# A change to a kernel

A Trainium2 kernel in raw Bass. Each change is traced through the code before it is run; then its result is given, and at the end why.

## The inputs

From the reference program:

~~~python
D_MODEL = 1024
BATCH = 1
SEQ = 256
DEPTH = 2
N_MIXERS = 2
N_META = 16
GRID_W = 64
NA_KH = 8
NA_KW = 16
NA_HEADS = 16
NA_HEAD_DIM = D_MODEL // NA_HEADS
DA_HEADS = 8
DA_HEAD_DIM = D_MODEL // (2 * DA_HEADS)
T5_BUCKETS = 32
T5_MAX_DIST = 128
Q_BLOCK = 128
D_FF = int(math.ceil(8 * D_MODEL / 3 / 128)) * 128
FFN_RES = 0.5
RMS_EPS = 1e-6
N_A_LAYERS = (DEPTH + 1) // 2
N_B_LAYERS = DEPTH // 2
DEPTH_2 = 1
MIX_WIDTH = D_MODEL
ATT_HEADS = 8
ATT_HEAD_DIM = 64
ATT_W = ATT_HEADS * ATT_HEAD_DIM
ROPE_DIM = ATT_HEAD_DIM // 4
ROPE_THETA = 500000.0
MOBA_BLOCK = 256
MOBA_TOPK = 3
Q_BLOCK_2 = 64
MLSTM_HEADS = 4
MLSTM_QK_DIM = 64
MLSTM_V_DIM = 128
ML_QK_W = MLSTM_HEADS * MLSTM_QK_DIM
ML_V_W = MLSTM_HEADS * MLSTM_V_DIM
MLSTM_CHUNK = 64
D_FF_2 = 4 * D_MODEL
EPS = 1e-6
IN_SPLITS = (ATT_W, ATT_W, ATT_W, ML_QK_W, ML_QK_W, ML_V_W, ML_V_W, MLSTM_HEADS, MLSTM_HEADS)
IN_WIDTH = 3 * ATT_W + 2 * ML_QK_W + 2 * ML_V_W + 2 * MLSTM_HEADS
_drawn_inputs = setup_inputs
def setup_inputs(seed=0):
    out = dict(first_inputs(seed))
    for name, value in second_inputs(seed + 1).items():
        if name != "x":
            out[name + "_2"] = value
    return out
def setup_inputs(seed=0):
    import zlib
    import numpy as np
    out = dict(_drawn_inputs(seed))
    spreads = {}
    factors = {'da_subln_g': 3.53,
     'g_mix_pre_2': 3.539,
     'b_igate_2': 64.0,
     'g_mlstm_out_2': 74.02,
     'g_mix_post_2': 16.738,
     'g_mlp_pre_2': 54.027,
     'g_mlp_post_2': 80.216}
    for name, (base, spread) in spreads.items():
        noise = np.random.default_rng([zlib.crc32(name.encode()), seed]).standard_normal(out[name].shape)
        drawn = base * np.exp(spread * noise) if base else spread * noise
        out[name] = __import__('jax').numpy.asarray(drawn.astype(out[name].dtype))
    for name, factor in factors.items():
        out[name] = (out[name] * factor).astype(out[name].dtype)
    return out
~~~

## The kernel

This version passes the check below. Parts that the changes do not touch are left out, as marked.

~~~python
import math
from contextlib import ExitStack
import numpy as np
import concourse.bass as bass
from concourse import mybir
ALU = mybir.AluOpType
ACT = mybir.ActivationFunctionType
AX_X = mybir.AxisListType.X
F32 = mybir.dt.float32
F32R = mybir.dt.float32r
I32 = mybir.dt.int32
P = 128
D = 1024
DC = D // P
NX = 256
NM = 16
NT = NX + NM
FF = 2816
FC = FF // P
FF2 = 4096
EPS = 1e-6
SCALE = 0.125
GRID_W, GRID_H, NA_KH, NA_KW = 64, 4, 8, 16
# ... lines 24 to 30 left out
SLOTS = 4
# ... lines 32 to 35 left out
G_NA_BQKV = 96
G_NA_BO = 120
# ... lines 38 to 42 left out
G_SUBLN = 164
G_COLS = 165
# ... lines 45 to 49 left out
NA, DA, MIX, MLP = 1, 4, 6, 7
# ... lines 51 to 60 left out
SPLIT_IN, SPLIT_HEADS = split_counts()
class Phase:
    def __init__(self, panel, group, panels, groups):
        self.p0, self.a0, self.panels, self.groups = panel, group, panels, groups
# ... lines 65 to 78 left out
PHASES = phases()
# ... lines 80 to 93 left out
def program(nc, A, out):
    with ExitStack() as ctx:
# ... lines 96 to 99 left out
        def sb(name, shape, dt=F32, at=None):
            cur = cursor if at is None else at
            t = nc.alloc_sbuf_tensor_at(name, shape, dt, offset=cur[0])
            cur[0] += (4 * int(np.prod(shape[1:])) + 63) // 64 * 64
            return t
# ... lines 105 to 109 left out
        x_hi = sb("x_hi", [P, DC, NT], F32R)
        x_lo_at = cursor[0]
        x_lo = sb("x_lo", [P, DC, NT], F32R)
# ... lines 113 to 119 left out
        rstd = sb("rstd", [P, 2, NT])
        sd = sb("sd", [P, NT])
        floor = sb("floor", [P, NT])
        gains = sb("gains", [P, G_COLS])
        ident = sb("ident", [P, P])
        ones = sb("ones", [P, P])
        eps = sb("eps", [P, 2])
# ... lines 127 to 133 left out
        stat = sb("stat", [P, 4, 16])
# ... lines 135 to 137 left out
        bias_at = region + 2 * FC * NT * 4
# ... lines 139 to 151 left out
        c = [x_lo_at]
        cosined = sb("cosined", [P, DC, NX], F32, c)
        c = [x_hi_at]
        ml_num = sb("ml_num", [P, 4, 2, P + 2], F32, c)
        c = [x_hi_at]
# ... lines 157 to 165 stand in the diff
        c = [region + 2 * (FF2 // P) * NX * 4]
        out_rows = sb("out_rows", [P, 2, D], F32, c)
        scaled_rows = sb("scaled_rows", [P, 2, D], F32, c)
        assert c[0] <= end
        c = [y_at]
        gain_wide = sb("gain_wide", [P, D], F32, c)
        assert c[0] <= z_at
        c = [sq_at]
        squares = sb("squares", [P, 512], F32, c)
# ... lines 175 to 178 left out
        meta_in = sb("meta_in", [16, NM], F32, c)
        bands = sb("bands", [16, BANDS], F32, c)
        assert c[0] <= z_at
        c = [end]
        line = sb("line", [8, 2 * NT - 1 - NM], F32, c)
        assert c[0] <= nc.sbuf_usable_end
        c = [region]
# ... lines 186 to 195 stand in the diff
        c = [y_at]
        na_early = sb("na_early", [P, 4, NT], F32, c)
        c = [z_at]
        logits = sb("logits", [P, 2, NT], F32, c)
        probs = sb("probs", [P, 3, NT], F32, c)
        turned = sb("turned", [P, 2, 3 * P], F32, c)
# ... lines 202 to 238 left out
        acc = ctx.enter_context(nc.psum_tensor("acc", [P, 2, 2, 512], F32))
        aux = ctx.enter_context(nc.psum_tensor("aux", [P, 4, 512], F32))
        acc_flat = acc[:, :, :, :].rearrange("p a b n -> p (a b) n")
# ... lines 242 to 249 left out
        panel_used = sem("panel_used")
        acc_free = sem("acc_free")
        x_hi_ready = sem("x_hi_ready")
        x_ready = sem("x_ready")
# ... lines 254 to 301 left out
        mixers = {}
        for k, tag in ((NA, "na"), (DA, "da"), (MIX, "mix")):
# ... lines 304 to 310 stand in the diff
        meta_scores = sem("meta_scores")
        meta_step = sem("meta_step")
        meta_exp = sem("meta_exp")
        meta_turn = sem("meta_turn")
        meta_copied = sem("meta_copied")
# ... lines 316 to 389 left out
        na_banks = [acc_flat[:, 0, :], acc_flat[:, 2, :]] + [aux[:, b, :] for b in (0, 1, 2, 3, 0, 1)]
        def out_bank(k, g):
            return acc[:, :, g % 2, :] if k == NA else acc[:, g % 2, :, :]
# ... lines 393 to 401 stand in the diff
            return 9 * (event // 2) + 4 * (event % 2)
        def banks(n, i, j):
# ... lines 404 to 408 left out
        def wait(eng, s, value):
            if isinstance(value, int) and value <= 0:
                return
            eng.wait_ge(s, value)
# ... lines 413 to 514 left out
        def _(pe):
# ... lines 516 to 538 left out
            def last_panel(k_, free, chunks, only, rhs_hi, rhs_lo):
# ... lines 540 to 545 left out
                for m in range(2):
                    for q, k in enumerate(chunks):
# ... lines 548 to 550 left out
                        mm = product(out_bank(k_, 1)[:, m, 0:tokens], w_hi[:, p % SLOTS, w], w_lo[:, p % SLOTS, w], rhs_hi[:, k, :],
                                     rhs_lo[:, k, :], only and q == 0, q == len(chunks) - 1)
                    mm.then_inc(panel_used if m else half_done, 1)
                sum_rest(k_, tokens)
            def first_panels(k_, tokens):
                n = 2 * k_
                ph = PHASES[n]
                for k in range(DC):
                    shared_chunk(n, SPLIT_IN[k_], tokens, k)
            def shared_chunk(n, base, tokens, k):
                    ph = PHASES[n]
                    pe.wait_ge(x_hi_ready, base + k + 1)
                    for j in range(2):
# ... lines 564 to 569 stand in the diff
                                nc.tensor.matmul(banks(n, 0, j)[:, m, 0:tokens], part[:, (ph.p0 + j) % SLOTS, w],
                                                 x_hi[:, k, 0:tokens], start=k == 0 and part is w_hi, stop=False)
                    pe.wait_ge(x_ready, base + k + 1)
                    for j in range(2):
                        for m in range(2):
                            w = slice(k * CW + m * P, k * CW + m * P + P)
                            mm = nc.tensor.matmul(banks(n, 0, j)[:, m, 0:tokens], w_hi[:, (ph.p0 + j) % SLOTS, w],
                                                  x_lo[:, k, 0:tokens], start=False, stop=k == DC - 1)
                        if k == DC - 1:
                            mm.then_inc(panel_used, 1)
# ... lines 580 to 664 left out
            def from_na_heads():
# ... lines 666 to 670 left out
                for c in range(8):
# ... lines 672 to 674 left out
                    pe.wait_ge(x_ready, SPLIT_HEADS[NA] + c + 1)
                    mm = chunk(out_bank(NA, 0)[:, :, 0:NT], slot, c, x_hi, x_lo, c, c == 0, c == 7)
                mm.then_inc(panel_used, 1)
                for j in (1, 2):
                    panel(n, 0, j, ph.a0 + j - 1, out_bank(NA, j), range(8), True, True, x_hi[:, :, 0:NT], x_lo[:, :, 0:NT],
                          lambda k: None)
                last_panel(NA, ph.a0 + 2, range(8), True, x_hi[:, :, 0:NT], x_lo[:, :, 0:NT])
# ... lines 682 to 693 stand in the diff
            def down(k_, units_before, rhs_hi, rhs_lo, parts, chunks_per_unit):
                n = 2 * k_ + 1
# ... lines 696 to 764 left out
            def keep_warm(bank, count):
                for _ in range(count):
                    nc.tensor.matmul(bank[:, 0:P], ones[:, :], ones[:, :], start=True, stop=True)
            def turn_values(k, b):
# ... lines 769 to 775 left out
                for c in (2 * b, 2 * b + 1):
# ... lines 777 to 781 left out
                    else:
                        pe.wait_ge(acc_free, ph.a0 + place + 1)
                    if b == 3 and c % 2 == 0:
                        pe.wait_ge(sd_ready, 2 * k + 1)
                    for t in range(2):
# ... lines 787 to 793 stand in the diff
                                                 proj[:, src, NX:NT], ident[:, :])
                    tr.then_inc(s["vm_turned"], 1)
            def mix_queries_turn(q):
                if q == 4:
                    pe.wait_ge(mixers[MIX]["v_copied"], 2)
                    pe.wait_ge(acc_free, PHASES[2 * MIX].a0 + 9)
                    rotate_chunk(0, aux[:, 0, 0:NX])
                    rotate_chunk(1, aux[:, 1, 0:NX])
            def mix_keys_turn(q):
# ... lines 803 to 924 left out
            def na_early_scores(q):
                s = mixers[NA]
                if q == 2:
                    pe.wait_ge(s["vm_copied"], 1)
                    pe.wait_ge(s["proj"], 9)
                    na_scores(0)
                if q == 6:
                    pe.wait_ge(s["logits"], 2)
                    na_scores(1)
            def da_scores(step):
# ... lines 935 to 949 stand in the diff
                def keys_turn(g):
                    pe.wait_ge(meta_gathered, 16 * g + 16)
                    for t in range(2):
                        tr = nc.tensor.transpose(aux[:, t, 3 * P:4 * P], gathered[:, g, t, :], ident[:, :])
                    tr.then_inc(keys_turned, 1)
                def blocks_add(g):
                    pe.wait_ge(keys_copied, g + 1)
                    pe.wait_ge(blocks_full, 16 * 16)
                    for t in range(2):
                        mm = nc.tensor.matmul(acc_flat[:, 2 * t + g, :], turned_meta[:, t, :], v_blocks[:, g, :],
                                              start=False, stop=True)
                    mm.then_inc(blocks_added, 1)
                for step in range(16 + 3):
# ... lines 963 to 989 left out
                    if 2 <= step <= 17:
                        pair = step - 2
                        pe.wait_ge(s["turned_copied"], pair + 1)
                        for u in (2 * pair, 2 * pair + 1):
                            v0, o = units[u][4], units[u][8]
                            for b in range(2):
                                w = 2 * P * (u % 2) + P * b
                                mm = nc.tensor.matmul(o, turned_pair[:, pair % 2, w:w + P], v_rows[:, b, v0:v0 + 64],
                                                      start=b == 0 and u % 16 in (0, 2), stop=False)
                        mm.then_inc(s["pv"], 1)
# ... lines 1000 to 1005 left out
                    if step == 17:
                        na_turn(2)
# ... lines 1008 to 1062 stand in the diff
            pe.wait_ge(in_full, 16 * 4)
            nc.tensor.transpose(aux[:, 3, 0:96], gain_rows[:, :], ident[0:96, 0:96])
            nc.tensor.transpose(aux[:, 3, 96:G_COLS], gain_rows2[:, :], ident[0:G_COLS - 96, 0:G_COLS - 96])\
                .then_inc(gains_turned, 1)
            for c in range(DC):
                if c % 4 == 0:
                    pe.wait_ge(x_full[c // 4], 16)
                wait(pe, h_ready, c - 2)
                bank = aux[:, c % 3, :]
# ... lines 1072 to 1075 left out
            def gates():
                pe.wait_ge(tail_step, 1)
                for c in range(DC):
                    mm = product(aux[0:36, 2, 0:NX], tail_hi[:, c, :], tail_lo[:, c, :],
                                 x_hi[:, c, 0:NX], x_lo[:, c, 0:NX], c == 0, c == DC - 1)
                mm.then_inc(gates_mm, 1)
            def rotate_chunk(c, bank):
                nc.tensor.matmul(bank[:, 0:NX], rotate[:, :], proj[:, c, 0:NX], start=True, stop=True)\
                    .then_inc(rope_mm, 1)
            ffns = [0, 2, 3, 5]
# ... lines 1086 to 1093 stand in the diff
                        if step == 2:
                            for hd in range(16):
                                q = slice(64 * (hd % 2), 64 * (hd % 2) + 64)
                                mm = nc.tensor.matmul(
                                    acc_flat[0:NM, 1 + 2 * (hd % 2), NM * (hd // 2):NM * (hd // 2) + NM],
                                    proj[q, hd // 2, NX:NT], proj[q, 8 + hd // 2, NX:NT], start=True, stop=True)
                            mm.then_inc(meta_scores, 1)
                        if step == 6:
                            pe.wait_ge(meta_step, 5)
                            for g in range(2):
                                tr = nc.tensor.transpose(acc_flat[:, 3, NM * g:NM * g + NM], meta_probs[:, 8 * g:8 * g + 8, :],
                                                         ident[0:NM, 0:NM])
                            tr.then_inc(meta_turn, 1)
                        if step == 8:
                            pe.wait_ge(meta_copied, 1)
                            pe.wait_ge(blocks_full, 16 * 16)
                            for g in range(2):
                                mm = nc.tensor.matmul(acc_flat[0:NM, 1 + 2 * g, :], meta_turned[:, g, :], v_blocks[:, g, :],
# ... lines 1112 to 1131 left out
        def _(act):
# ... lines 1133 to 1169 left out
            def load_table(func):
                wait(act, table_loaded, loads[0])
                nc.scalar.activation(warm[:, 1:2], warm[:, 0:1], func).then_inc(table_loaded, 1)
                loads[0] += 1
# ... lines 1174 to 1301 left out
            def na_exp(u):
# ... lines 1303 to 1306 left out
                    nc.scalar.activation(na_prob(u), logits[:, u % 2, :], ACT.Exp, scale=-1.0,
                                         bias=neg_max[:, u:u + 1], accum_out=row_sums[:, u:u + 1]).then_inc(s["probs"], 1)
            def da_exp(step):
                s = mixers[DA]
                for u in (2 * step, 2 * step + 1):
                    act.wait_ge(s["logits"], u + 1)
                    if u % 2 == 0:
                        wait(act, s["mixed"], step - 1)
                    nc.scalar.activation(da_probs[:, u % 4, :], logits[:, u % 2, :], ACT.Exp, scale=-1.0,
                                         bias=neg_max[:, u:u + 1], accum_out=row_sums[:, u:u + 1])\
                        .then_inc(s["probs"], 1)
# ... lines 1318 to 1340 stand in the diff
                src = aux[:, b, :].rearrange("p (c t n) -> p c t n", c=2, t=2)
                dst = v_rows[:, :, 2 * P * b:2 * P * b + 2 * P].rearrange("p t (c n) -> p c t n", c=2)
# ... lines 1343 to 1349 stand in the diff
                    nc.scalar.activation(v_meta[0:NM, :].rearrange("p (a n) -> p a n", a=2), aux[0:NM, 0:2, :],
                                         ACT.Copy).then_inc(s["vm_copied"], 1)
# ... lines 1352 to 1386 left out
            def split(n, i, j):
                if isinstance(i, int) and i == 0 and j < 2:
                    if n == 0 and j == 0:
                        high(n, 0, 2)
                        high(n, 0, 3)
                        deviation_in(0, NT)
                        load_table(ACT.Silu)
                    if n == 0 and j == 1:
                        tables_in()
                    if n > 0 and j == 0:
                        high(n, 0, 4)
                    return
                if n > 0 and isinstance(i, int) and (i, j) == (0, 2):
                    return
                high(n, i, j + 2)
# ... lines 1402 to 1404 left out
            for k in range(8):
# ... lines 1406 to 1408 left out
                if k in (NA, DA, MIX):
                    s = mixers[k]
                    def step(i, j):
# ... lines 1412 to 1417 left out
                        if (i, j) == (2, 2) and k != MIX:
                            load_table(ACT.Exp)
                        if k == MIX:
                            mix_part(i, j)
# ... lines 1422 to 1430 stand in the diff
                            for m in range(2):
                                col = (2 - i) * 8 + 2 * j + m
                                ins = nc.scalar.activation(
                                    proj[:, col, :], z[:, j % 2, 0, m, :], ACT.Identity,
                                    bias=gains[:, G_NA_BQKV + col:G_NA_BQKV + col + 1])
                            ins.then_inc(s["proj"], 1)
                    bodies(n, step)
                    if k == NA:
# ... lines 1439 to 1444 left out
                        for c in range(8):
                            if c == 2:
                                high(n, 2, 5)
                            act.wait_ge(s["o_turned"], c + 1)
                            nc.scalar.activation(x_hi[:, c, :], na_banks[c][:, 0:NT], ACT.Copy).then_inc(x_hi_ready, 1)
                        act.wait_ge(lam_step, 2)
# ... lines 1451 to 1462 stand in the diff
                            if c < 4:
                                act.wait_ge(s["o_turned"], q + 1)
# ... lines 1465 to 1468 left out
                            nc.scalar.activation(x_hi[:, c, 0:NX], src, ACT.Copy).then_inc(x_hi_ready, 1)
# ... lines 1470 to 1506 left out
        def _(dve):
# ... lines 1508 to 1517 left out
            def reciprocal(k, tokens):
                dve.wait_ge(sd_ready, 2 * k + 1)
                nc.vector.reciprocal(rstd[:, 0, 0:tokens], floor[:, 0:tokens]).then_inc(rstd_ready, 1)
                dve.wait_ge(rstd_ready, max(2 * k, 1))
# ... lines 1522 to 1594 left out
            def first_step(i, j):
                return isinstance(i, int) and i == 0 and j == 0
            def split(n, i, j):
                if isinstance(i, int) and i == 0 and j < 3:
                    if n == 0 and j == 0:
                        low(n, 0, 2)
                        low(n, 0, 3)
                    if j == (1 if n > 0 else 2):
                        low(n, 0, 4)
                    return
                low(n, i, j + 2)
# ... lines 1606 to 1799 left out
            def da_logits(u):
                s = mixers[DA]
                q, kk, bias = da_unit(u)
                dve.wait_ge(s["scores"], u + 1)
                wait(dve, s["probs"], u - 1)
                nc.vector.tensor_tensor_reduce(
                    out=logits[:, u % 2, :], in0=aux[:, u % 2, 0:NT], in1=bias, scale=-1.0,
                    scalar=3e38, op0=ALU.add, op1=ALU.min, accum_out=neg_max[:, u:u + 1]).then_inc(s["logits"], 1)
            def na_attention(between):
# ... lines 1809 to 1813 left out
                for pair in range(16 + 1):
# ... lines 1815 to 1820 left out
                    if pair >= 1:
                        v = pair - 1
                        dve.wait_ge(s["turned"], v + 1)
                        wait(dve, s["pv"], v - 1)
                        if v == 1:
# ... lines 1826 to 1832 stand in the diff
                    if part == 0:
                        dve.wait_ge(s["probs"], u + 2)
                        nc.vector.reciprocal(row_recip[:, u:u + 2], row_sums[:, u:u + 2]).then_inc(s["weighted"], 1)
                    else:
                        dve.wait_ge(s["weighted"], 2 * idx + 1)
                        nc.vector.scalar_tensor_tensor(
                            out=row_recip[:, u + 1:u + 2], in0=row_sums[:, u:u + 1], scalar=lam[:, 5:6],
                            in1=row_recip[:, u + 1:u + 2], op0=ALU.mult, op1=ALU.mult).then_inc(s["weighted"], 1)
                def mix(idx):
                    u = 2 * idx
                    dve.wait_ge(s["weighted"], 2 * idx + 2)
                    wait(dve, s["turned"], idx - 1)
# ... lines 1845 to 1863 stand in the diff
                units = slice(2 * first, 2 * first + 16)
                if 0 in tiles:
                    if k == NA:
                        dve.wait_ge(blocks_added, first // 8 + 1)
                    else:
                        dve.wait_ge(s["pv"], 2 * first + 16)
                    nc.vector.reciprocal(row_recip[:, units], row_sums[:, units]).then_inc(s["o_step"], 1)
                    dve.wait_ge(s["o_step"], first // 8 + 1)
# ... lines 1872 to 1874 left out
                for t in tiles:
                    bank = acc_flat[:, 2 * t + first // 8, :] if k == NA else acc_flat[:, 2 + t, :]
# ... lines 1877 to 2001 left out
            for k in range(8):
# ... lines 2003 to 2005 left out
                if k in (NA, DA, MIX):
                    s = mixers[k]
                    def step(i, j):
                        p, a = i * 4 + (ph.p0 + j), i * 4 + (ph.a0 + j)
                        queries = i == 2 and (k != MIX or j < 2)
                        if k == NA:
                            wait(dve, s["proj"], 4 * i + j - 1)
# ... lines 2013 to 2018 left out
                        if (i, j) == (2, 3) and k == NA:
                            dve.wait_ge(masked, 32)
# ... lines 2021 to 2031 stand in the diff
                            dve.wait_ge(cols_turned, 1)
                            nc.vector.tensor_copy(r_col[:, :, :].rearrange("p a b -> p (a b)"), aux[:, 2, 0:8])
                            nc.vector.tensor_copy(floor_col[:, :, :].rearrange("p a b -> p (a b)"), aux[:, 2, 8:16])\
# ... lines 2035 to 2047 stand in the diff
                        if k == MIX:
                            mix_part(i, j)
                    bodies(n, step)
                    if k == NA:
# ... lines 2052 to 2089 left out
                        for c in range(8):
# ... lines 2091 to 2094 left out
                            dve.wait_ge(x_hi_ready, SPLIT_HEADS[k] + c + 1)
                            nc.vector.tensor_tensor(x_lo[:, c, :], na_banks[c][:, 0:NT], x_hi[:, c, :].bitcast(F32),
                                                    ALU.subtract).then_inc(x_ready, 1)
                        dve.wait_ge(lam_exp, 1)
                        nc.vector.tensor_tensor(lam[:, 4:5], lam[:, 3:4], lam[:, 2:3], ALU.subtract).then_inc(lam_exp, 1)
# ... lines 2100 to 2121 stand in the diff
                        mix_gate(4)
                        mix_gate(5)
# ... lines 2124 to 2201 left out
        def _(pool):
# ... lines 2203 to 2211 left out
            for k in range(8):
# ... lines 2213 to 2215 left out
                if k == NA:
                    for u in range(32):
                        t, hd = u // 2 % 2, u // 4 * 2 + u % 2
                        pool.wait_ge(mixers[NA]["probs"], u + 1)
                        nc.gpsimd.tensor_copy(gathered[:, hd // 8, t, NM * (hd % 8):NM * (hd % 8) + NM],
                                              na_prob(u)[:, NX:NT]).then_inc(meta_gathered, 1)
# ... lines 2222 to 2229 stand in the diff
                    nc.gpsimd.memset(tail_lo[:, :, :].bitcast(F32), 0.0).then_inc(tail_hi_ready, 1)
                    pool.wait_ge(tail_hi_ready, 1)
# ... lines 2232 to 2234 left out
                    nc.gpsimd.tensor_tensor(tail_lo[:, :, 0:4], tail[:, :, 0:4], tail_hi[:, :, 0:4].bitcast(F32), ALU.subtract)
                    nc.gpsimd.tensor_tensor(tail_lo[:, :, 32:36], tail[:, :, 4:8], tail_hi[:, :, 32:36].bitcast(F32),
                                            ALU.subtract).then_inc(tail_step, 1)
# ... lines 2238 to 2260 left out
    first = np.clip(col - NA_KW // 2, 0, GRID_W - NA_KW)
# ... lines 2262 to 2272 left out
    for hd in range(4):
# ... lines 2274 to 2286 left out
def kernel(**inputs):
# ... lines 2288 to 2293 left out
    A = {name: nc.dram_tensor(f"in_{name}", a.shape, mybir.dt.from_np(a.dtype), kind="ExternalInput").ap()
# ... lines 2295 to 2299 left out
~~~

## The check

Each version is built for the chip and then run in the instruction-level simulator with its race detector on. The run must end, and the outputs must be finite and agree with the reference within bounds. A version can fail by a data race, a semaphore race, a deadlock, NaN or inf, wrong values, a read of memory that it has not written, or a refusal by the build. The simulator fills memory that was never written with NaN and refuses most reads of bytes that still belong to an earlier tile.

## Change 1, to the kernel above

~~~diff
--- before.py
+++ after.py
@@ -157,9 +157,6 @@
         na_probs = sb("na_probs", [P, 16, NT], F32, c)
         c = [sq_at]
         gathered = sb("gathered", [P, 2, 2, P], F32, c)
-        c = [x_lo_at]
-        da_mix = sb("da_mix", [P, 2, 3 * P], F32, c)
-        da_turned = sb("da_turned", [P, 2, 3 * P], F32, c)
         c = [z_at + 2 * NT * 4]
         da_probs = sb("da_probs", [P, 4, NT], F32, c)
         assert c[0] <= z_at + 8 * NT * 4
@@ -186,10 +183,15 @@
         proj = sb("proj", [P, 24, NT], F32, c)
         v_rows = sb("v_rows", [P, 2, D], F32, c)
         v_meta = sb("v_meta", [P, D], F32, c)
+        after_values = c[0]
         o_meta = sb("o_meta", [NM, D], F32, c)
         meta_probs = sb("meta_probs", [NM, 16, NM], F32, c)
         meta_turned = sb("meta_turned", [P, 2, NM], F32, c)
         v_blocks = sb("v_blocks", [P, 2, 512], F32, c)
+        assert c[0] <= bias_at
+        c = [after_values]
+        da_mix = sb("da_mix", [P, 2, 3 * P], F32, c)
+        da_turned = sb("da_turned", [P, 2, 3 * P], F32, c)
         assert c[0] <= bias_at
         c = [y_at]
         o_rows = sb("o_rows", [P, 2, D], F32, c)
@@ -304,7 +306,8 @@
             names = ["v_turned", "v_copied", "v_copied_act", "scores", "logits", "probs", "turned", "turned_copied", "pv",
                      "evicted", "o_step", "o_turned"]
             names += {NA: ["proj", "vm_turned", "vm_copied"],
-                      DA: ["vm_turned", "vm_copied", "stats", "weighted", "mixed", "sd"], MIX: []}[k]
+                      DA: ["vm_turned", "vm_copied", "stats", "weighted", "mixed", "sd", "rstd", "o_step_pool"],
+                      MIX: []}[k]
             mixers[k] = {n: sem(f"{tag}_{n}") for n in names}
         values_padded = sem("values_padded")
         mix_padded = sem("mix_padded")
@@ -393,9 +396,13 @@
         def na_prob(u):
             return na_early[:, u, :] if u < 4 else na_probs[:, u % 16, :]
         def da_unit(u):
-            t, hd, half = u // 16, u // 2 % 8, u % 2
+            t, hd, half = u // 2 % 2, u // 4, u % 2
             q = slice(64 * half, 64 * half + 64)
             return proj[q, hd, P * t:P * t + P], proj[q, 8 + hd, 0:NT], da_bias[:, hd, t, ::-1]
+        def da_bank(idx):
+            return acc_flat[:, idx % 4, 0:P] if idx < 14 else aux[:, idx - 14, 0:P]
+        def head_bank(c):
+            return aux[:, (c + 2) % 4, 0:NX]
         def additions(event):
             return 3 * event
         def squares_before(event):
@@ -564,6 +571,8 @@
                         if k == 0:
                             pe.wait_ge(w_lo_ready, ph.p0 + j + 1)
                             pe.wait_ge(acc_free, ph.a0 - 1 + (1 if n == 2 * NA + 2 else j))
+                            if n == 2 * DA + 1:
+                                pe.wait_ge(mixers[DA]["evicted"], 14)
                         for m in range(2):
                             w = slice(k * CW + m * P, k * CW + m * P + P)
                             for part in (w_hi, w_lo):
@@ -682,12 +691,12 @@
             def from_turning_heads(k_, tokens):
                 n = 2 * k_ + 1
                 ph = PHASES[n]
-                keep_warm(aux[:, 1, :], 10)
-                for c in range(8 + 2):
-                    if c < 8:
-                        turn_head(k_, c, False)
-                    if c >= 2:
-                        shared_chunk(n, SPLIT_HEADS[k_], tokens, c - 2)
+                turn_head(k_, 0)
+                turn_head(k_, 1)
+                for c in range(8):
+                    shared_chunk(n, SPLIT_HEADS[k_], tokens, c)
+                    if c + 2 < 8:
+                        turn_head(k_, c + 2)
                 panel(n, 0, 2, None, banks(n, 0, 2), range(8), True, True, x_hi[:, :, 0:tokens], x_lo[:, :, 0:tokens],
                       lambda k: None)
                 last_panel(k_, ph.a0 + 2, range(8), True, x_hi[:, :, 0:tokens], x_lo[:, :, 0:tokens])
@@ -787,7 +796,7 @@
                         tr = nc.tensor.transpose(aux[:, b, NX * (c % 2) + P * t:NX * (c % 2) + P * t + P],
                                                  proj[:, src, P * t:P * t + P], ident[:, :])
                 tr.then_inc(s["v_turned"], 1)
-                if b == 3 and k != MIX:
+                if (k, b) in ((NA, 3), (DA, 2)):
                     pe.wait_ge(s["v_copied"], 2)
                     for c, src in enumerate(V_SRC[k]):
                         tr = nc.tensor.transpose(aux[0:NM, c // 4, P * (c % 4):P * (c % 4) + P],
@@ -935,15 +944,14 @@
                 for u in (2 * step, 2 * step + 1):
                     q, kk, bias = da_unit(u)
                     nc.tensor.matmul(aux[:, u % 2, 0:NT], q, kk, start=True, stop=True).then_inc(mixers[DA]["scores"], 1)
-            def da_early_scores(q):
-                s = mixers[DA]
-                if q == 2:
-                    pe.wait_ge(s["vm_copied"], 1)
+            def da_third_panel(q):
+                if q == 6:
+                    pe.wait_ge(mixers[DA]["vm_copied"], 1)
                     pe.wait_ge(acc_free, PHASES[2 * DA].a0 + 9)
-                    da_scores(0)
-                if q == 6:
-                    pe.wait_ge(s["logits"], 2)
-                    da_scores(1)
+                    da_step(0)
+            def da_fourth_panel(q):
+                if q in (1, 4, 7):
+                    da_step((1, 4, 7).index(q) + 1)
             def na_attention(between):
                 s = mixers[NA]
                 units = attention_units(NA)
@@ -1008,55 +1016,65 @@
                         na_turn(3)
                     if step in (10, 17):
                         blocks_add(step // 17)
+            def da_turn(idx):
+                s = mixers[DA]
+                if idx == 0:
+                    pe.wait_ge(s["v_copied_act"], 2)
+                    pe.wait_ge(mix_padded, 1)
+                pe.wait_ge(s["mixed"], idx + 1)
+                wait(pe, s["turned_copied"], idx - 1)
+                bank = aux[:, 2 + idx % 2, :]
+                for b in range(3):
+                    tr = nc.tensor.transpose(bank[:, P * b:P * b + P], da_mix[:, idx % 2, P * b:P * b + P], ident[:, :])
+                tr.then_inc(s["turned"], 1)
+            def da_values(idx):
+                s = mixers[DA]
+                v0 = P * (idx // 2)
+                if idx == 0:
+                    pe.wait_ge(acc_free, PHASES[2 * DA].a0 + 11)
+                if idx == 2:
+                    pe.wait_ge(acc_free, PHASES[2 * DA].a0 + 12)
+                pe.wait_ge(s["turned_copied"], idx + 1)
+                wait(pe, s["evicted"], idx - 3)
+                if idx == 14:
+                    pe.wait_ge(s["logits"], 32)
+                for b in range(3):
+                    values_ = v_rows[:, b, v0:v0 + P] if b < 2 else v_meta[:, v0:v0 + P]
+                    mm = nc.tensor.matmul(da_bank(idx), da_turned[:, idx % 2, P * b:P * b + P], values_,
+                                          start=b == 0, stop=b == 2)
+                mm.then_inc(s["pv"], 1)
+            def da_step(step):
+                s = mixers[DA]
+                wait(pe, s["logits"], 2 * step)
+                if step == 12:
+                    pe.wait_ge(acc_free, PHASES[2 * DA].a0 + 12)
+                da_scores(step)
+                if step >= 4:
+                    da_values(step - 4)
+                if step >= 2:
+                    da_turn(step - 2)
             def da_attention():
-                s = mixers[DA]
-                for step in range(16 + 4):
-                    if step == 4:
-                        pe.wait_ge(acc_free, PHASES[2 * DA].a0 + 12)
-                    if 2 <= step < 16:
-                        pe.wait_ge(s["logits"], 2 * step)
-                        if step < 4:
-                            keep_warm(aux[:, 0, 3 * P:], 6)
-                        da_scores(step)
-                    if 16 <= step < 18:
-                        pe.wait_ge(s["logits"], 32)
-                        keep_warm(aux[:, 0, 3 * P:], 6)
-                    if step >= 4:
-                        idx = step - 4
-                        o = acc_flat[:, idx % 4, 0:P]
-                        v0 = P * (idx % 8)
-                        pe.wait_ge(s["turned_copied"], idx + 1)
-                        wait(pe, s["evicted"], idx - 3)
-                        for b in range(3):
-                            values_ = v_rows[:, b, v0:v0 + P] if b < 2 else v_meta[:, v0:v0 + P]
-                            mm = nc.tensor.matmul(o, da_turned[:, idx % 2, P * b:P * b + P], values_,
-                                                  start=b == 0, stop=b == 2)
-                        mm.then_inc(s["pv"], 1)
-                    if 2 <= step < 18:
-                        idx = step - 2
-                        if idx == 0:
-                            pe.wait_ge(s["v_copied_act"], 2)
-                            pe.wait_ge(mix_padded, 1)
-                        pe.wait_ge(s["mixed"], idx + 1)
-                        wait(pe, s["turned_copied"], idx - 1)
-                        bank = aux[:, 2 + idx % 2, :]
-                        for b in range(3):
-                            tr = nc.tensor.transpose(bank[:, P * b:P * b + P], da_mix[:, idx % 2, P * b:P * b + P], ident[:, :])
-                        tr.then_inc(s["turned"], 1)
-            def turn_head(k, c, meta):
+                for step in range(4, 16):
+                    da_step(step)
+                keep_warm(aux[:, 3, 3 * P:], 4)
+                da_turn(14)
+                da_values(12)
+                keep_warm(aux[:, 2, 3 * P:], 4)
+                da_turn(15)
+                for idx in (13, 14, 15):
+                    da_values(idx)
+            def turn_head(k, c):
                 s = mixers[k]
-                base = SPLIT_HEADS[k]
-                if k == NA and c % 4 == 0:
-                    pe.wait_ge(s["evicted"], 2 + c // 2)
-                    if c == 0:
-                        pe.wait_ge(meta_copied, 2)
-                if k == DA:
-                    pe.wait_ge(s["o_step"], c + 1)
-                wait(pe, x_ready, base + c - 3 if c >= 4 else 0)
+                if 2 <= c < 6:
+                    pe.wait_ge(s["o_step_pool"], c - 1)
+                else:
+                    pe.wait_ge(s["o_step"], c + 1 if c < 2 else c - 3)
+                if c in (2, 3):
+                    pe.wait_ge(s["evicted"], c + 13)
+                if c >= 4:
+                    pe.wait_ge(x_ready, SPLIT_HEADS[k] + c - 3)
                 for t in range(2):
-                    tr = nc.tensor.transpose(aux[:, c % 4, P * t:P * t + P], o_rows[:, t, P * c:P * c + P], ident[:, :])
-                if meta:
-                    tr = nc.tensor.transpose(aux[:, c % 4, NX:NT], o_meta[:, P * c:P * c + P], ident[0:NM, 0:NM])
+                    tr = nc.tensor.transpose(head_bank(c)[:, P * t:P * t + P], o_rows[:, t, P * c:P * c + P], ident[:, :])
                 tr.then_inc(s["o_turned"], 1)
             pe.wait_ge(const_ready, 1)
             keep_warm(aux[:, 0, :], 26)
@@ -1086,8 +1104,8 @@
             for k in range(8):
                 _, _, _, tokens, tokens_out = SUBS[k]
                 from_x(k, tokens, (lambda j: turn_values(k, j)) if k in (NA, DA, MIX) else None,
-                       {NA: na_early_scores, DA: da_early_scores, MIX: mix_keys_turn}.get(k),
-                       mix_queries_turn if k == MIX else None)
+                       {NA: na_early_scores, DA: da_fourth_panel, MIX: mix_keys_turn}.get(k),
+                       {DA: da_third_panel, MIX: mix_queries_turn}.get(k))
                 if k == NA:
                     s = mixers[NA]
                     def meta_part(step):
@@ -1318,23 +1336,37 @@
             def da_attention():
                 s = mixers[DA]
                 def evict(idx):
-                    t, hd = divmod(idx, 8)
+                    hd, t = divmod(idx, 2)
                     act.wait_ge(s["pv"], idx + 1)
                     wait(act, s["stats"], idx - 7)
                     squares = sq[:, :, :, :].rearrange("p a b n -> p (a b n)")
                     scale = row_recip[:, 2 * idx:2 * idx + 1]
-                    nc.scalar.activation(squares[:, P * (idx % 8):P * (idx % 8) + P], acc_flat[:, idx % 4, 0:P],
+                    nc.scalar.activation(squares[:, P * (idx % 8):P * (idx % 8) + P], da_bank(idx),
                                          ACT.Square, scale=scale, accum_out=stat[:, 0, idx:idx + 1]).then_inc(s["stats"], 1)
-                    nc.scalar.activation(o_rows[:, t, P * hd:P * hd + P], acc_flat[:, idx % 4, 0:P], ACT.Copy,
+                    nc.scalar.activation(o_rows[:, t, P * hd:P * hd + P], da_bank(idx), ACT.Copy,
                                          scale=scale).then_inc(s["evicted"], 1)
-                for step in range(16 + 4):
-                    if 2 <= step < 16:
-                        da_exp(step)
-                    if step == 18:
-                        load_table(ACT.Sqrt)
-                    if step >= 4:
-                        evict(step - 4)
-                act.wait_ge(s["stats"], 16)
+                def deviations(first, last):
+                    act.wait_ge(s["stats"], last)
+                    nc.scalar.activation(stat[:, 1, first:last], stat[:, 0, first:last], ACT.Sqrt, bias=eps[:, 0:1],
+                                         scale=1.0 / P).then_inc(s["sd"], 1)
+                def head_high(c):
+                    act.wait_ge(s["o_turned"], c + 1)
+                    nc.scalar.activation(x_hi[:, c, 0:NX], head_bank(c), ACT.Copy,
+                                         scale=gains[:, G_SUBLN:G_SUBLN + 1]).then_inc(x_hi_ready, 1)
+                for step in range(4, 16):
+                    da_exp(step)
+                    evict(step - 4)
+                load_table(ACT.Sqrt)
+                deviations(0, 12)
+                evict(12)
+                evict(13)
+                head_high(0)
+                evict(14)
+                head_high(1)
+                evict(15)
+                deviations(12, 16)
+                for c in range(2, 8):
+                    head_high(c)
             def values(k, b):
                 s = mixers[k]
                 act.wait_ge(s["v_turned"], b + 1)
@@ -1343,7 +1375,7 @@
                 if k == MIX:
                     dst = v_ml[:, :, 2 * b - 4:2 * b - 2, 0:P].rearrange("p t c n -> p c t n")
                 nc.scalar.activation(dst, src, ACT.Copy).then_inc(s["v_copied_act"], 1)
-                if b == 3 and k != MIX:
+                if (k, b) in ((NA, 3), (DA, 2)):
                     act.wait_ge(s["vm_turned"], 1)
                     if k == DA:
                         act.wait_ge(values_padded, 1)
@@ -1422,9 +1454,12 @@
                         if (i, j) == (2, 3) and k == NA:
                             for u in range(4):
                                 na_exp(u)
+                        if (i, j) == (2, 2) and k == DA:
+                            da_exp(0)
                         if (i, j) == (2, 3) and k == DA:
-                            da_exp(0)
                             da_exp(1)
+                            da_exp(2)
+                            da_exp(3)
                         if k == NA:
                             a = i * 4 + (ph.a0 + j)
                             act.wait_ge(acc_free, a + 1)
@@ -1451,12 +1486,6 @@
                         nc.scalar.activation(lam[:, 2:4], lam[:, 0:2], ACT.Exp).then_inc(lam_exp, 1)
                     if k == DA:
                         da_attention()
-                        nc.scalar.activation(stat[:, 1, :], stat[:, 0, :], ACT.Sqrt, bias=eps[:, 0:1],
-                                             scale=1.0 / P).then_inc(s["sd"], 1)
-                        for c in range(8):
-                            act.wait_ge(s["o_turned"], c + 1)
-                            nc.scalar.activation(x_hi[:, c, 0:NX], aux[:, c % 4, 0:NX], ACT.Copy,
-                                                 scale=gains[:, G_SUBLN:G_SUBLN + 1]).then_inc(x_hi_ready, 1)
                     if k == MIX:
                         mix_attention()
                         for q, c in enumerate(mix_heads):
@@ -1826,7 +1855,7 @@
                             dve.wait_ge(s["proj"], 12)
                         nc.vector.tensor_copy(turned_pair[:, v % 2, :], aux[:, 2 + v % 2, :]).then_inc(s["turned_copied"], 1)
                 keys_copy(1)
-            def da_attention():
+            def da_attention(steps):
                 s = mixers[DA]
                 def weights(idx, part):
                     u = 2 * idx
@@ -1845,19 +1874,25 @@
                     nc.vector.scalar_tensor_tensor(
                         out=da_mix[:, idx % 2, 0:NT], in0=da_probs[:, (u + 1) % 4, :], scalar=row_recip[:, u + 1:u + 2],
                         in1=da_probs[:, u % 4, :], op0=ALU.mult, op1=ALU.add).then_inc(s["mixed"], 1)
-                for step in range(16 + 2):
+                def copy(idx):
+                    dve.wait_ge(s["turned"], idx + 1)
+                    wait(dve, s["pv"], idx - 1)
+                    nc.vector.tensor_copy(da_turned[:, idx % 2, :], aux[:, 2 + idx % 2, 0:3 * P])\
+                        .then_inc(s["turned_copied"], 1)
+                for step in steps:
                     for half in range(2):
-                        if 2 <= step < 16:
+                        if step < 16:
                             da_logits(2 * step + half)
-                        if 1 <= step < 17:
+                        if step >= 1:
                             weights(step - 1, half)
+                    if step == 16:
+                        mix(15)
+                        copy(14)
+                        copy(15)
+                        continue
                     if step >= 2:
-                        idx = step - 2
-                        dve.wait_ge(s["turned"], idx + 1)
-                        wait(dve, s["pv"], idx - 1)
-                        nc.vector.tensor_copy(da_turned[:, idx % 2, :], aux[:, 2 + idx % 2, 0:3 * P])\
-                            .then_inc(s["turned_copied"], 1)
-                    if 1 <= step < 17:
+                        copy(step - 2)
+                    if step >= 1:
                         mix(step - 1)
             def evict_rows(k, first, tiles=(0, 1)):
                 s = mixers[k]
@@ -2021,11 +2056,13 @@
                             dve.wait_ge(s["proj"], 11)
                             for u in range(4):
                                 na_logits(u)
-                        if (i, j) == (2, 3) and k == DA:
+                        if (i, j) == (2, 2) and k == DA:
+                            split(n, i, j)
                             dve.wait_ge(lam_exp, 3)
                             dve.wait_ge(da_bias_full, 16 * 16)
-                            for u in range(4):
-                                da_logits(u)
+                            da_attention(range(0, 1))
+                        if (i, j) == (2, 3) and k == DA:
+                            da_attention(range(1, 2))
                         if (i, j) == (2, 3) and k == MIX:
                             rope_chunk(4, aux[:, 0, 0:NX], 3)
                             rope_chunk(5, aux[:, 1, 0:NX], 4)
@@ -2035,13 +2072,14 @@
                                 .then_inc(cols_copied, 1)
                         if (i, j) == (2, 3) and k in SHARED_OUT:
                             split(n, i, j)
+                            da_attention(range(2, 4))
                         if (i, j) != (2, 3) or k != MIX:
                             evacuate(n, i, j, tokens, dst, p, SCALE if queries else None)
                         if (i, j) == (2, 2) and k == MIX:
                             dve.wait_ge(rope_sin, 2)
                             rope_chunk(0, aux[:, 0, 0:NX], 1)
                             rope_chunk(1, aux[:, 1, 0:NX], 2)
-                        if not first_step(i, j) and (i, j) != (2, 3):
+                        if not first_step(i, j) and (i, j) != (2, 3) and (k != DA or (i, j) != (2, 2)):
                             split(n, i, j)
                         if (i, j) >= (0, 3) and (i, j) <= (1, 3):
                             unscale_h(k, 4 * i + j - 3)
@@ -2100,22 +2138,32 @@
                         dve.wait_ge(lam_exp, 2)
                         nc.vector.tensor_scalar(lam[:, 5:6], lam[:, 4:5], LAMBDA_INIT, None, ALU.subtract).then_inc(lam_exp, 1)
                     if k == DA:
-                        da_attention()
-                        dve.wait_ge(s["sd"], 1)
-                        nc.vector.reciprocal(stat[:, 2, :], stat[:, 1, :]).then_inc(s["sd"], 1)
-                        dve.wait_ge(s["sd"], 2)
-                        for c in range(10):
-                            if c < 8:
-                                o = o_rows[:, :, P * c:P * c + P]
-                                nc.vector.tensor_tensor(
-                                    o, o, stat[:, 2, c:16:8].unsqueeze(2).broadcast_to([P, 2, P]), ALU.mult)\
-                                    .then_inc(s["o_step"], 1)
-                            if c >= 2:
-                                dve.wait_ge(x_hi_ready, SPLIT_HEADS[k] + c - 1)
-                                nc.vector.scalar_tensor_tensor(
-                                    out=x_lo[:, c - 2, 0:NX], in0=aux[:, (c - 2) % 4, 0:NX],
-                                    scalar=gains[:, G_SUBLN:G_SUBLN + 1], in1=x_hi[:, c - 2, 0:NX].bitcast(F32),
-                                    op0=ALU.mult, op1=ALU.subtract).then_inc(x_ready, 1)
+                        da_attention(range(4, 17))
+                        def deviations_turned(part, first, last):
+                            dve.wait_ge(s["sd"], part)
+                            nc.vector.reciprocal(stat[:, 2, first:last], stat[:, 1, first:last]).then_inc(s["rstd"], 1)
+                            dve.wait_ge(s["rstd"], part)
+                        def head_scaled(c):
+                            o = o_rows[:, :, P * c:P * c + P]
+                            dve.wait_ge(s["evicted"], 2 * c + 2)
+                            nc.vector.tensor_tensor(
+                                o, o, stat[:, 2, 2 * c:2 * c + 2].unsqueeze(2).broadcast_to([P, 2, P]), ALU.mult)\
+                                .then_inc(s["o_step"], 1)
+                        def head_low(c):
+                            dve.wait_ge(x_hi_ready, SPLIT_HEADS[k] + c + 1)
+                            nc.vector.scalar_tensor_tensor(
+                                out=x_lo[:, c, 0:NX], in0=head_bank(c), scalar=gains[:, G_SUBLN:G_SUBLN + 1],
+                                in1=x_hi[:, c, 0:NX].bitcast(F32), op0=ALU.mult, op1=ALU.subtract).then_inc(x_ready, 1)
+                        deviations_turned(1, 0, 12)
+                        head_scaled(0)
+                        head_scaled(1)
+                        head_low(0)
+                        head_low(1)
+                        deviations_turned(2, 12, 16)
+                        head_scaled(6)
+                        head_scaled(7)
+                        for c in range(2, 8):
+                            head_low(c)
                     if k == MIX:
                         mix_attention()
                         dve.wait_ge(sig_ready, 1)
@@ -2222,8 +2270,15 @@
                 if k == DA:
                     pool.wait_ge(sum_ready, 2 * DA)
                     nc.gpsimd.memset(v_meta[:, :], 0.0).then_inc(values_padded, 1)
-                    pool.wait_ge(panel_used, PHASES[2 * DA].p0 + 12)
                     nc.gpsimd.memset(da_mix[:, :, NT:], 0.0).then_inc(mix_padded, 1)
+                    s = mixers[DA]
+                    pool.wait_ge(s["rstd"], 1)
+                    pool.wait_ge(s["evicted"], 12)
+                    for c in range(2, 6):
+                        o = o_rows[:, :, P * c:P * c + P]
+                        nc.gpsimd.tensor_tensor(
+                            o, o, stat[:, 2, 2 * c:2 * c + 2].unsqueeze(2).broadcast_to([P, 2, P]), ALU.mult)\
+                            .then_inc(s["o_step_pool"], 1)
                 if k == MIX:
                     pool.wait_ge(mix_full, 16 * 7)
                     nc.gpsimd.memset(tail_hi[:, :, :].bitcast(F32), 0.0)
~~~

### Trace

1. Hunks in diff order.
- `da_mix`, `da_turned` leave `x_lo_at` for `after_values`.
- DA gains semaphores `rstd`, `o_step_pool`.
- `da_unit` becomes head-major; `da_bank` and `head_bank` are new.
- `shared_chunk` gains `evicted >= 14`.
- `from_turning_heads` is reordered.
- The DA meta turn moves to b=2.
- `da_third_panel` and `da_fourth_panel` start steps 0 to 3 early.
- `da_turn`, `da_values`, `da_step` rebuild the PE loop, with `keep_warm` into aux banks 3 and 2.
- ACT splits the deviations and interleaves head copies; its exps move earlier.
- DVE runs attention in ranges, with `copy` and new head scaling.
- Pool scales heads 2 to 5 and pads `da_mix` earlier.

2. Space. From `region`: proj 24·272·4 = 26112, `v_rows` 8192, `v_meta` 4096, so `after_values` = 38400. The NA tensors add 4096+1024+128+4096, reaching 47744. `bias_at` is 2·22·272·4 = 47872. The DA pair adds 6144, reaching 44544. Both asserts hold. The pair overlaps the NA metadata tensors, among others. The padding memset follows the `v_meta` memset behind `sum_ready`, in the same old hidden area. The move also keeps `x_lo` intact while panels (2,2) and (2,3) still read it.

3. Indices. u=6 gives t=1, hd=1; idx=3 gives `divmod(3,2)` = (1,1) and v0=128. Head c owns stat columns 2c and 2c+1. For c=7 these are 14 and 15, inside part two (12:16). Heads 2 to 5 own 4 to 11, inside 0:12. The layouts agree.

4. Are query columns present in time? Steps 0 to 3 need heads 0 and 1, panel (2,0): `a0 + 9` is waited for. Steps 4 to 7 need panel (2,1); the visible waits in `da_step(4)` come after its scores, but the fourth panel reuses that panel's accumulator, which implies `a0 + 10`. The wait inside `from_x` itself is left out. Steps 8 to 11 follow the `a0 + 11` in `da_values(0)`, and step 12 waits for `a0 + 12`.

5. Can the early stages lock? DVE (2,2) takes logits 0 and 1 from the PE's q=6, which needs `vm_copied`, supplied by ACT's b=2 copy. The old `vm_copied` wait at q=2 of the last panel implies that `turn_values` runs before q=2, so b=3 also precedes `v_copied_act >= 2` at q=4. In (2,3), DVE step 1 gives logits=4 and mixed=1; then `split`; then step 2. ACT needs logits 5 for `da_exp(2)`, so its own `high` call must precede that. The caller is in left-out lines; no printed line shows a lock.

6. Middle trip, s=8. PE waits logits 16, scores, values(4) with `turned_copied >= 5` and `evicted >= 1`, then turn(6) with `mixed >= 7` and `turned_copied >= 5`. DVE step 7 ended with mix(6), giving mixed=7. DVE step 8 does copy(6) with `turned >= 7` and `pv >= 5`, both from this PE step. ACT `da_exp(8)` waits mixed 7. The pipeline advances.

7. Is the first warm burst separated from the vector reader? PE step 15 ends with `da_turn(13)`: its bank is `aux[:, 2 + 13 % 2, :]` = aux bank 3, columns 0:384, and turned becomes 14. The next PE instructions are `keep_warm(aux[:, 3, 3 * P:], 4)`, four matmuls into bank 3, columns 384:512, all 128 partitions. No wait stands between. On DVE, `copy(13)` waits for turned 14 and then reads `aux[:, 3, 0:3 * P]`.

8. Could an earlier wait put copy(13) ahead of the burst? The last PE waits are `logits >= 30`, `turned_copied >= 12`, `evicted >= 8`, `mixed >= 14` and, for turn(13), `turned_copied >= 12`. Copy(13) is the fourteenth copy, and it cannot begin until turn(13) has finished. The burst therefore has no ordering with it. DVE needs only turned and `pv >= 12`, which values(11) in the same PE step already supplied before the turn. Once its earlier logits and weight work is done, it can start reading while the burst writes.

9. Do disjoint columns excuse it? The Trainium skill's PSUM page says that a TensorE write and a VectorE access to one bank and quadrant at once collide even at disjoint columns, and need guarding by bank. All four quadrants coincide here. The removed bursts used bank 0 after `pe.wait_ge(s["logits"], 2 * step)`, or after logits 32, so its reader had finished. Those waits left with the block.

10. The second burst repeats it. `da_turn(14)` writes bank 2 and raises turned to 15; then `keep_warm(aux[:, 2, 3 * P:], 4)` follows with no copy(14) wait, since values(12) asks only `turned_copied >= 13`. DVE `copy(14)` reads bank 2 after turned 15, though after mix(15), so overlap is less sure there.

11. Tail banks. Values 14 and 15 use aux 0 and 1 after `logits >= 32`. Head 0 uses aux 2 and head 1 aux 3, after values(15) waited for 16 copies. Head 2 uses aux 0 with evicted 15, head 3 aux 1 with evicted 16. Head 6 returns to aux 0 with three `x_ready` heads, covering head 2. The output panels reuse acc after evicted 14; idx 13 is the last acc user.

12. Tail semaphores. `o_step` counts heads 0, 1, 6, 7 as 1 to 4, and `c - 3` gives 3 and 4. Pool gives 1 to 4 for heads 2 to 5, matched by `c - 1`. Pool waits rstd 1 and evicted 12, so its twelve units are both written and scaled from ready statistics. DVE `head_low(1)` needs ACT `head_high(1)`, after evict(14), whose pv the PE posts before the heads. No cycle appears. Pool operands are all SBUF.

13. Weighing. The relocation, counts and tail hold on the printed lines; ACT's split position is unseen. The finding is the unguarded PE write into aux bank 3 beside DVE's copy(13), first met after step 15, repeated on bank 2. It needs the check to judge PSUM by bank rather than by bytes, which leaves some doubt. The forecast is a PSUM bank conflict reported as a data race.

Verdict before the run: it fails with a data race (chance of passing: 36 in 100).

### Result

The version failed with a data race.

~~~text
PsumBankConflict: PSUM bank conflict (core 0): DVE READ(aux) and the earlier PE WRITE(aux) both use PSUM bank 7, partitions 0-31, and nothing orders them: the earlier instruction is PE instruction #6615 and engine DVE is only synchronized with PE instructions through #6611.
Prior Instruction I-6306 :  PE Matmult out=[dt.float32@aux_set+1920:[[2048, 128], [1, 128]]] in=[dt.float32@ones_64_set:[[128, 128], [1, 128]], dt.float32@ones_64_set:[[128, 128], [1, 128]]] start_tensor_calc=True stop_tensor_calc=True tile_size=(128, 128) tile_position=(0, 0) 
Current Instruction I-12643 : DVE TensorCopy wait:S[da_pv]>=12 out=[dt.float32@da_turned_107_set+384:[[768, 128], [1, 384]]] in=[dt.float32@aux_set+1536:[[2048, 128], [1, 384]]]  update:S[da_turned_copied]++1
~~~

## Trying a fix

Steps 7 and 8 found it: bank 7 is `aux` bank 3; the Matmult's +1920 is column 384, the TensorCopy's +1536 with `da_pv` 12 is copy(13). Step 10's bank 2 burst needs the same cure. Bank 3 after fourteen copies serves both bursts.

~~~diff
--- before.py
+++ after.py
@@ -1057,8 +1057,9 @@
                 for step in range(4, 16):
                     da_step(step)
+                pe.wait_ge(mixers[DA]["turned_copied"], 14)
                 keep_warm(aux[:, 3, 3 * P:], 4)
                 da_turn(14)
                 da_values(12)
-                keep_warm(aux[:, 2, 3 * P:], 4)
+                keep_warm(aux[:, 3, 3 * P:], 4)
                 da_turn(15)
                 for idx in (13, 14, 15):
~~~

Fourteen copies mean copy(13) has left bank 3, and copy(15), its next reader, waits for turn(15), which follows both bursts. Bank 2 is left to copy(14). No lock arises: copy(13) needs only `turned` 14, `pv` 12 and logits whose scores PE step 15 already issued. The remaining doubt is the rebuilt tail with its head scaling, which the first stop hid, and accuracy; recounted, its semaphores and banks hold. Chance of passing: 84 in 100.

The patched version passed the check.

The run confirms that bank 3 behind fourteen copies satisfies the check; no chip ran the patched version. It cures the fault and keeps both bursts, giving up the first burst's overlap with `copy(13)`; the second already came after it, since `da_turn(14)` waits for `mixed` 15 and `mix(14)` follows `copy(13)` on DVE. No run tested either edit alone. The forecast's "needs only" is too narrow: in DVE step 15, `da_logits` and `weights(14, 0)` come before `copy(13)`, and the latter waits for `probs` 30.

## Why change 1 failed

The rule that decides the case is on the Trainium skill's PSUM page, and the check applies it: accesses by two engines are kept apart by bank and quadrant, since disjoint columns still collide.

Before the change, `da_attention` warmed bank 0 behind waits on `logits`, so DVE's reads of the scores there had ended.

By that page a chip would be harmed if the accesses overlap: `PSUM_COLLISION` and mostly wrong data for the reader. Not run.

The trace in hindsight. The forecast was right. Steps 7 and 8 decided it, and step 9 supplied the bank rule.

Step 9 is false in "Those waits left with the block": `wait(pe, s["logits"], 2 * step)` stands in `da_step`, and the wait for 32 stands in `da_values` at idx 14. Neither guards banks 3 or 2. Its "The removed bursts used bank 0" also misses one: the diff removes `keep_warm(aux[:, 1, :], 10)` from `from_turning_heads`, which used bank 1 with no wait printed beside it.

Step 4 is false in "the visible waits in `da_step(4)` come after its scores": the wait for logits 8 comes before them, while the waits on `acc_free`, `turned_copied` and `mixed` come after.

Step 12 is false in "its twelve units": Pool scales heads 2 to 5, which are eight units (4 to 11), while `evicted` 12 covers twelve.

Steps 4 and 5 rested partly on left-out code of `from_x` and ACT's split. The patched version keeps those lines and passes, which settles both doubts for the simulator. The result also settles that the check judges by bank. Step 10's second conflict, on aux bank 2, was not reached, and the patched version has no burst there.

To carry over. When warm-up matmuls are moved or retargeted, check that they are ordered against every other engine's read or write of the same PSUM bank and quadrant, even when the columns are disjoint.
